# A change to a kernel

A Trainium2 kernel in Tile for eight cores. Each change is traced through the code before it is run; then its result is given, and at the end why.

## The inputs

From the reference program:

~~~python
D_MODEL = 2048
BATCH = 1
SEQ = 256
DEPTH = 1
CHUNK = 64
M_WIDTH = D_MODEL // 2
R_WIDTH = D_MODEL - M_WIDTH
M_HEADS = 4
M_HEAD_DIM = M_WIDTH // M_HEADS
R_BLOCKS = 8
R_BLOCK_DIM = R_WIDTH // R_BLOCKS
CONV_WIDTH = 4
LRU_C = 8.0
N_GROUPS = 4
EXPERTS_PER_GROUP = 8
N_EXPERTS = N_GROUPS * EXPERTS_PER_GROUP
TOP_K = 2
D_EXPERT = D_MODEL // 4
MOE_BLOCK = 128
EPS = 1e-6
IN_SPLITS = [M_WIDTH, M_WIDTH, M_WIDTH, M_WIDTH, M_HEADS, M_HEADS, R_WIDTH, R_WIDTH]
IN_WIDTH = sum(IN_SPLITS)
kernel_name = 'hybrid_mlstm_rglru_hmoe_block'
_first_inputs = setup_float32
_narrow_inputs = setup_float32
~~~

The reference program's inputs, by name, type and shape, before any split over the cores:

~~~text
x: bfloat16 [1, 256, 2048]
c: bfloat16 [1, 2048]
w_ada: bfloat16 [1, 2048, 12288]
b_ada: bfloat16 [1, 12288]
w_in: bfloat16 [1, 2048, 6152]
b_gates: bfloat16 [1, 8]
conv_qk: bfloat16 [1, 4, 2048]
mh_norm_g: bfloat16 [1, 1024]
lru_conv_w: bfloat16 [1, 4, 1024]
lru_conv_b: bfloat16 [1, 1024]
w_lru_a: bfloat16 [1, 8, 128, 128]
b_lru_a: bfloat16 [1, 1024]
w_lru_x: bfloat16 [1, 8, 128, 128]
b_lru_x: bfloat16 [1, 1024]
lru_lambda: bfloat16 [1, 1024]
lru_norm_g: bfloat16 [1, 1024]
w_out: bfloat16 [1, 2048, 2048]
w_group: bfloat16 [1, 2048, 4]
b_group: bfloat16 [1, 4]
w_router: bfloat16 [1, 2048, 32]
b_router: bfloat16 [1, 32]
w_e_gate: bfloat16 [1, 32, 2048, 512]
w_e_up: bfloat16 [1, 32, 2048, 512]
w_e_down: bfloat16 [1, 32, 512, 2048]
final_g: bfloat16 [2048]
~~~

## The kernel

This version passes the check below. Parts that the changes do not touch are left out, as marked.

~~~python
import numpy as np
from contextlib import ExitStack
from concourse import bass, mybir
BF = mybir.dt.bfloat16
F32 = mybir.dt.float32
I32 = mybir.dt.int32
OP = mybir.AluOpType
AF = mybir.ActivationFunctionType
AX = mybir.AxisListType
A4 = ("core_a", "core_b")
A8 = ("core_a", "core_b", "hbm")
ALL = [list(range(8))]
EPS = 1e-6
LN64 = 4.1588830833596715
def input_shard_spec():
    return {
        "mh_norm_g": (None, A4),
        "lru_conv_w": (None, None, A4),
        "lru_conv_b": (None, A4),
        "b_lru_a": (None, A4),
        "b_lru_x": (None, A4),
        "lru_lambda": (None, A4),
# ... lines 23 to 30 left out
def kernel(tc, ins, outs):
    nc = tc.nc
    V, S, G, T, Y = nc.vector, nc.scalar, nc.gpsimd, nc.tensor, nc.sync
    NU = 5
    NF = 12
# ... lines 36 to 47 left out
    with tc.sbuf_pool(name="cst", bufs=1) as cst, tc.sbuf_pool(name="wring", bufs=11) as wring, \
            tc.sbuf_pool(name="big", bufs=3) as big, tc.sbuf_pool(name="sm", bufs=2) as sm, \
            tc.psum_pool(name="pa", bufs=4) as pa, tc.psum_pool(name="pb", bufs=4) as pb:
        def bank(pool=pb):
            return pool.tile([128, 512], F32, name="bank")
        def wtile():
            return wring.tile([128, 4096], BF, name="w")
        def bigt(dt=BF):
            return big.tile([128, 4096], BF, name="bigt")
        cT = cst.tile([128, 16], BF, name="cT")
        S.dma_start(out=cT[:], in_=ins["c"][0].rearrange("(p a) -> p a", a=16))
        x_sb = big.tile([128, 2, 2048], BF, name="bigt")
# ... lines 60 to 65 left out
        ag1 = cst.tile([128, 8, 4], F32, name="ag1")
        agh = cst.tile([128, 8, 7], F32, name="agh")
        yall = cst.tile([128, 8, 2, 256], BF, name="yall")
        x1all = cst.tile([128, 8, 2, 256], BF, name="x1all")
        lgall = cst.tile([128, 8, 2, 37], F32, name="lgall")
        rs = yall
        fin = x1all
        fss = cst.tile([128, 8, 2], F32, name="fss")
        stream = []
        def dep(inst, other, sync=False):
            tc.add_manual_dep(inst.ins, other.ins.name, mybir.DependencyInfo(mybir.DependencyClass.Sync if sync else mybir.DependencyClass.NoSync, mybir.DependencyReason.DATA), reason="order")
        def bulk1(out, in_, free=False, **kw):
            if free:
                Y.dma_start(out=out, in_=in_, **kw)
                return
            d = Y.dma_start(out=out, in_=in_, **kw)
            if len(stream) >= 4:
                dep(d, stream[-4], True)
            stream.append(d)
        def bulk(out, in_, split, n=4, **kw):
            for q in range(n):
                if split == 1 and out.shape[1] == 2 and n == 4:
                    o, i = out[:, q // 2, (q % 2) * 1024:(q % 2 + 1) * 1024], in_[:, q // 2, (q % 2) * 1024:(q % 2 + 1) * 1024]
                else:
                    w = out.shape[1] // n
                    o, i = out[:, q * w:(q + 1) * w], in_[:, q * w:(q + 1) * w]
                bulk1(o, i, **kw)
        def table(name, after):
            p = S.preload_act_table_set(name)
            if after is not None:
                dep(p, after)
            return p
        brow2 = cst.tile([2, 256], BF, name="brow2")
        prow = cst.tile([14, 256], BF, name="prow")
        cq = ins["conv_qk"][0].rearrange("j (g c) -> j g c", g=2)
        Y.dma_start(out=prow[0:4, :], in_=cq[:, 0, bass.ds(h4 * 256, 256)])
        idf = cst.tile([128, 128], F32, name="idf")
        G.memset(idf[:], 0.0)
        G.affine_select(out=idf[:], in_=idf[:], compare_op=OP.not_equal, fill=1.0, base=0, pattern=[[-1, 128]], channel_multiplier=1)
        brow = cst.tile([6, 256], BF, name="brow")
# ... lines 106 to 113 left out
        def load_ada(s):
            t = wtile()
            v = t[:].rearrange("p (a c) -> p a c", c=256)
            bulk(v, wav[:, :, s, bass.ds(pid, 1), :].rearrange("p a r c -> p a (r c)"), 8)
            wada[s] = v
        load_ada(1)
        load_ada(0)
        wr = cst.tile([128, 2, 36], BF, name="wr")
        bg = cst.tile([1, 8], BF, name="bg")
        brt = cst.tile([1, 36], BF, name="brt")
        fgr = cst.tile([1, 256], BF, name="fgr")
        G.dma_start(out=fgr[:], in_=ins["final_g"][:].unsqueeze(0))
        wlr = cst.tile([128, 2, 2, 128], BF, name="wlr")
        oh = cst.tile([128, 192], F32, name="oh")
        xsh = cst.tile([128, 2, 256], BF, name="xsh")
        wiv = ins["w_in"][0].rearrange("(a p) c -> p a c", p=128)
        c0 = par * 4104
        def load_in(c, cond=None, n=4):
            t = wtile()
            v = t[:].rearrange("p (a c) -> p a c", c=256)
            kw = dict(n=n) if cond is None else dict(cond=cond, n=n, free=True)
            bulk(v, wiv[:, :, bass.ds(c, 256)], 8, **kw)
            return v
# ... lines 137 to 139 left out
        wg = cst.tile([128, 16, 8], BF, name="wg")
        Y.dma_start(out=wg[:], in_=wiv[:, :, 4096:4104])
        ohr = cst.tile([1, 192], F32, name="ohr")
# ... lines 143 to 155 left out
        w15 = cst.tile([128, 2, 256], BF, name="w15")
# ... lines 157 to 192 left out
        idb = cst.tile([128, 128], BF, name="idb")
        V.tensor_copy(idb[:], idf[:])
        onef = cst.tile([128, 128], F32, name="onef")
        V.memset(onef[:], 1.0)
        zrow = cst.tile([1, 128], BF, name="zrow")
        V.memset(zrow[:], 0.0)
        oneb = cst.tile([128, 256], BF, name="oneb")
        V.memset(oneb[:], 1.0)
        e6 = cst.tile([6, 6, 2], BF, name="e6")
        V.memset(e6[:], 0.0)
        V.tensor_copy(e6[:, :, 0], idf[0:6, 0:6])
        upf = cst.tile([128, 128], F32, name="upf")
        G.affine_select(out=upf[:], in_=onef[:], compare_op=OP.is_ge, fill=0.0, base=0, pattern=[[1, 128]], channel_multiplier=-1)
        G.tensor_copy(xsh[:], x_sb[:, :, bass.ds(pid * 256, 256)])
        sub = cst.tile([128, 128], BF, name="sub")
        G.affine_select(out=sub[:], in_=oneb[:, 0:128], compare_op=OP.is_gt, fill=0.0, base=0, pattern=[[1, 128]], channel_multiplier=-1)
        neg = cst.tile([128, 128], F32, name="neg")
        V.tensor_scalar(neg[:], upf[:], -1e30, 1e30, OP.mult, OP.add)
        iot = cst.tile([128, 256], BF, name="iot")
        G.iota(iot[:], pattern=[[1, 256]], base=1, channel_multiplier=0, allow_small_or_imprecise_dtypes=True)
        epst = cst.tile([128, 3], F32, name="epst")
# ... lines 214 to 217 left out
        def rsq(out, ssum, scale, tb=None):
            i = S.activation(out, ssum, AF.Ln, bias=eps, scale=scale)
            if tb is not None:
                dep(i, tb)
            return S.activation(out, out, AF.Exp, scale=-0.5)
        with tc.collective(replica_groups=ALL, sems=11, shared_outs=[ag1[:], agh[:], yall[:], x1all[:], lgall[:], fss[:]]) as cc:
            ct = sm.tile([128, 16], F32, name="ct")
# ... lines 225 to 228 left out
            cs = sm.tile([128, 16], F32, name="cs")
            V.tensor_tensor(cs[:], ct[:], cT[:], OP.mult)
            chl = cst.tile([128, 16, 2], BF, name="chl")
            V.tensor_copy(chl[:, :, 0], cs[:])
            V.tensor_tensor(chl[:, :, 1], cs[:], chl[:, :, 0], OP.subtract)
            mod = cst.tile([128, 6, 2], F32, name="mod")
# ... lines 235 to 247 left out
            ss = cst.tile([128, 3], F32, name="ss")
            rst = cst.tile([128, 2], F32, name="rst")
            sq = big.tile([128, 2, 2048], BF, name="bigt")
# ... lines 251 to 261 left out
            for g in range(4):
                pt = bank(pa)
                pv = pt[:].bitcast(BF).rearrange("p (a t c) -> p a t c", a=4, t=2)
                for k in range(4):
                    for t in range(2):
                        i = T.transpose(pv[:, k, t, :], xn[:, t, (4 * g + k) * 128:(4 * g + k + 1) * 128], idb[:])
                        if lastT is not None:
                            dep(i, lastT)
# ... lines 270 to 279 left out
            my1 = cst.tile([128, 4], F32, name="my1")
# ... lines 281 to 285 left out
            pc = cst.tile([128, 2, 14], F32, name="pc")
            ptp = bank()
            for i in range(2):
                lastP = T.transpose(ptp[:].bitcast(BF)[:, i * 14:(i + 1) * 14], prow[:, i * 128:(i + 1) * 128], idb[0:14, 0:14])
                dep(lastP, lastT)
                lastT = lastP
            V.tensor_copy(pc[:].rearrange("p i c -> p (i c)"), ptp[:].bitcast(BF)[:, 0:28])
            warm = bank()
            for _ in range(9):
                i = T.matmul(warm[:, 0:256], idb[:], xT[:, 0], start=True, stop=True)
                dep(i, lastT)
                lastT = i
            p = bank()
            ohb = cst.tile([1, 192], BF, name="ohb")
# ... lines 300 to 304 left out
            dg = mx.tile([128, 2, 2, 4, 128], BF, name="dg")
            for k in range(2):
                for i in range(2):
                    for j in range(4):
                        G.tensor_scalar(dg[:, k, i, j], idb[:], pc[:, i, 4 * k + j:4 * k + j + 1], None, OP.mult)
            rawA = mx.tile([128, 2, 259], BF, name="rawA")
            rawB = mx.tile([128, 2, 259], BF, name="rawB")
# ... lines 312 to 322 left out
            ls = cst.tile([128, 2], F32, name="ls")
            lab = sm.tile([128, 2], F32, name="lab")
# ... lines 325 to 343 left out
            def conv(k, raw, p, after=None):
                for i in range(2):
                    for j in range(4):
                        m = T.matmul(p[:, i * 256:(i + 1) * 256], dg[:, k, i, j, :], raw[:, i, j:j + 256], start=(j == 0), stop=(j == 3))
                        if after is not None:
                            dep(m, after)
                            after = None
                return m
# ... lines 352 to 359 left out
            ysend = cst.tile([128, 2, 256], BF, name="ysend")
            payh = cst.tile([128, 7], F32, name="payh")
            G.memset(payh[:], 0.0)
            gm = mx.tile([128, 2, 2, 4], F32, name="gm")
            V.tensor_tensor(gm[:].rearrange("p t k c -> p (t k) c"), gp[:, 0:16].rearrange("p (t c) -> p t c", c=4),
                            oh[:, 32:36].unsqueeze(1).broadcast_to([128, 4, 4]), OP.mult)
            gif = mx.tile([128, 2, 2], F32, name="gif")
            V.tensor_reduce(gif[:].rearrange("p t k -> p (t k)"), gm[:].rearrange("p t k c -> p (t k) c"), AX.X, OP.add)
            ig, fg = gif[:, :, 0], gif[:, :, 1]
            lf = mx.tile([128, 2], F32, name="lf")
            ab = mx.tile([128, 2], F32, name="ab")
# ... lines 371 to 376 left out
            lfb = mx.tile([128, 2, 128], F32, name="lfb")
# ... lines 378 to 380 left out
            def cums(after):
                dep(T.matmul(fp[:, 0:1], upf[:], lf[:, 0:1], start=True, stop=True), after)
                T.matmul(fp[:, 1:2], onef[:], lf[:, 0:1], start=True, stop=False)
                T.matmul(fp[:, 1:2], upf[:], lf[:, 1:2], start=False, stop=True)
                T.matmul(fp[:, 256:384], lfb[:, 0], upf[:], start=True, stop=True)
                T.matmul(fp[:, 384:512], lfb[:, 0], onef[:], start=True, stop=False)
                return T.matmul(fp[:, 384:512], lfb[:, 1], upf[:], start=False, stop=True)
            m = inproj(wB, rawB, m, cums)
            xr = mx.tile([128, 2, 256], F32, name="xr")
            xrb = mx.tile([128, 2, 256], BF, name="xrb")
# ... lines 391 to 393 left out
            ac = mx.tile([128, 2], F32, name="ac")
            V.tensor_tensor(ac[:], ig, fp[:, 0:2], OP.subtract)
            acb = mx.tile([128, 2], F32, name="acb")
            V.tensor_scalar(acb[:], ac[:], -LN64, None, OP.add)
            dgA = mx.tile([128, 2, 128], F32, name="dgA")
            for t in range(2):
                V.tensor_scalar(dgA[:, t], idf[:], ac[:, t:t + 1], None, OP.mult)
            wrf = cst.tile([128, 2, 36], F32, name="wrf")
            G.tensor_copy(wrf[:], wr[:])
            b8 = cst.tile([1, 36], F32, name="b8")
            G.tensor_scalar(b8[:], brt[:], 0.125, None, OP.mult)
            with tc.If(evn) as cnd:
# ... lines 406 to 408 left out
                zer = mx.tile([128, 256], F32, name="zer")
                V.memset(zer[:], 0.0)
                M = mx.tile([128, 256], F32, name="M")
                V.tensor_tensor_scan(M[:], ap[:, 0:256], zer[:], 0.0, OP.max, OP.max)
                X = mx.tile([128, 3, 128], F32, name="X")
# ... lines 414 to 416 left out
                E = mx.tile([128, 3, 128], F32, name="E")
                dep(S.activation(E[:, 0:2], X[:, 0:2], AF.Exp, bias=acb[:, 0:1], scale=-1.0), tb)
                S.activation(E[:, 2], X[:, 2], AF.Exp, bias=acb[:, 1:2], scale=-1.0)
                emb = mx.tile([128, 256], F32, name="emb")
# ... lines 421 to 425 left out
                for k, p in enumerate((cvA, cvB)):
                    th = mx.tile([128, 512], F32, name=f"th{k}")
                    lastk = S.activation(th[:], p[:], AF.Tanh, scale=0.5)
                    dep(lastk, tb)
                    qt = mx.tile([128, 2, 256], BF, name=f"qk{k}")
# ... lines 431 to 433 left out
                va = mx.tile([128, 2, 256], BF, name="va")
# ... lines 435 to 448 left out
                P = mx.tile([128, 3, 128], BF, name="P")
                V.tensor_tensor(P[:].rearrange("p a c -> p (a c)"), sp[:, 0:384], E[:].rearrange("p a c -> p (a c)"), OP.mult)
                og = mx.tile([128, 2, 256], F32, name="og")
                gh = mx.tile([128, 2], F32, name="gh")
                V.tensor_scalar(gh[:], pc[:, :, 8], 0.5, None, OP.mult)
                def oproj(i, lo, hi, p, after):
                    for a in range(lo, hi):
                        m = T.matmul(p[:, 0:256], wD[:, a, i * 128:(i + 1) * 128], hnT[:, a], start=(a == 0), stop=(a == 15))
                        if after is not None:
                            dep(m, after)
                            after = None
                    return m
# ... lines 461 to 466 left out
                den = mx.tile([128, 256], F32, name="den")
                d2 = mx.tile([128, 256], BF, name="d2")
# ... lines 469 to 474 left out
                nsq = mx.tile([128, 2, 256], BF, name="nsq")
# ... lines 476 to 484 left out
                for i in range(2):
                    m_ = T.matmul(sn[:, 0:256], oneb[:, 0:128], nsq[:, i], start=(i == 0), stop=False)
                    if i == 0:
                        dep(m_, m)
                m = T.matmul(sn[:, 0:256], idb[:], d2[:], start=False, stop=True)
                ng = mx.tile([128, 2, 256], F32, name="nog")
                for i in range(2):
# ... lines 492 to 509 left out
            with cnd.Else():
                hb = mx.tile([128, 2, 2], F32, name="hb")
# ... lines 512 to 514 left out
                for k in range(2):
                    p = bank()
                    tt = mx.tile([128, 2, 256], F32, name=f"tg{k}")
# ... lines 518 to 532 left out
                aa = mx.tile([128, 2, 256], F32, name="og")
# ... lines 534 to 536 left out
                ge = mx.tile([128, 2, 256], F32, name="th0")
                gq = mx.tile([128, 2, 256], F32, name="th1")
                V.scalar_tensor_tensor(gq[:], gr, 0.044715, gr, OP.mult, OP.mult)
                V.scalar_tensor_tensor(gq[:], gq[:], 1.0, gr, OP.add, OP.mult)
                tl_ = mx.tile([128, 2, 256], F32, name="tl")
# ... lines 542 to 558 left out
                ysq = mx.tile([128, 2, 256], BF, name="nsq")
                sp = bank()
                rr = mx.tile([128, 2, 256], F32, name="nog")
# ... lines 562 to 583 left out
            sc2 = cst.tile([128, 2], F32, name="sc2")
            V.tensor_scalar(sc2[:], mod[:, 4, :], 1.0, None, OP.add)
            wsc = cst.tile([128, 2, 36], F32, name="wsc")
# ... lines 587 to 589 left out
            xshT = cst.tile([128, 2, 256], F32, name="xshT")
            pxt = bank()
            for i in range(2):
                for t in range(2):
                    m = T.transpose(pxt[:].bitcast(BF)[:, i * 256 + t * 128:i * 256 + (t + 1) * 128], xsh[:, t, i * 128:(i + 1) * 128], idb[:])
                    dep(m, lastT)
                    lastT = m
            V.tensor_copy(xshT[:].rearrange("p i c -> p (i c)"), pxt[:].bitcast(BF)[:, 0:512])
            warm = bank()
            for _ in range(7):
                m = T.matmul(warm[:], idb[:], hnT[:, 0:2].rearrange("p a c -> p (a c)"), start=True, stop=True)
                dep(m, lastT)
                lastT = m
            cc.wait_inc(cc.sems[1], inc, acquire=[yall[:]])
            x1T = cst.tile([128, 2, 256], F32, name="x1T")
            x1b = cst.tile([128, 2, 256], BF, name="x1b")
            sqT = lt.tile([128, 2, 256], F32, name="sqT", bufs=1)
            xsT = lt.tile([128, 2, 256], BF, name="xsT", bufs=1)
            pay = cst.tile([128, 2, 37], F32, name="pay")
# ... lines 609 to 632 left out
            for t in range(2):
                for i in range(2):
                    m_ = T.transpose(p2[:].bitcast(BF)[:, t * 256 + i * 128:t * 256 + (i + 1) * 128], xsT[:, i, t * 128:(t + 1) * 128], idb[:])
                    dep(m_, m)
                    m = m_
# ... lines 638 to 641 left out
            x1 = lt.tile([128, 2, 256], BF, name="x1", bufs=1)
            gfb = lt.tile([128, 512], F32, name="gfb", bufs=1)
            fgb_t = lt.tile([128, 256], BF, name="fgb", bufs=1)
            g2b, fgb = gfb[:, 0:256], fgb_t[:]
            g2c = cst.tile([128, 2], F32, name="g2c")
            G.tensor_copy(g2c[:], agh[:, bass.ds(h4 * 2 + 1, 1), bass.ds(par * 2 + 3, 2)].rearrange("p o c -> p (o c)"))
            g2d = cst.tile([128, 2], F32, name="g2d")
# ... lines 649 to 651 left out
            for t in range(2):
                for i in range(2):
                    m_ = T.transpose(p[:, (t * 2 + i) * 128:(t * 2 + i + 1) * 128], x1T[:, i, t * 128:(t + 1) * 128], idf[:])
                    dep(m_, m)
                    m = m_
            S.copy(x1[:].rearrange("p t c -> p (t c)"), p[:])
            dgt = lt.tile([128, 2, 128], F32, name="dgt", bufs=1)
            for i in range(2):
                G.tensor_scalar(dgt[:, i], idf[:], g2c[:, i:i + 1], None, OP.mult)
            lbc = lt.tile([36, 1], F32, name="lbc", bufs=1)
            V.tensor_reduce(lbc[:], agh[0:36, :, 2:3].rearrange("p r c -> p c r"), AX.X, OP.add)
            lbb = lt.tile([36, 128], F32, name="lbb", bufs=1)
# ... lines 664 to 668 left out
            lb = lt.tile([128, 36], F32, name="lb", bufs=1)
            S.copy(lb[:], p[:, 0:36])
            warm = bank()
            for _ in range(9):
                m_ = T.matmul(warm[:], idb[:], hnT[:, 0:2].rearrange("p a c -> p (a c)"), start=True, stop=True)
                dep(m_, m)
                m = m_
            P8 = [bank(pa) for _ in range(4)] + [bank() for _ in range(4)]
            rot = [0]
            def nxt():
                rot[0] += 1
                return P8[5 + rot[0] % 3]
            cc.wait_inc(cc.sems[4], incl, acquire=[lgall[:]])
            lg = lt.tile([128, 2, 37], F32, name="lg", bufs=1)
            V.tensor_reduce(lg[:].rearrange("p t c -> p (t c)"), lgall[:].rearrange("p r t c -> p (t c) r"), AX.X, OP.add)
            r2 = cst.tile([128, 2], F32, name="r2")
            rsq(r2[:], lg[:, :, 36], 1.0 / 2048, tbr)
            L = lt.tile([128, 2, 36], F32, name="L", bufs=1)
            lgb = lt.tile([128, 2], BF, name="lgb", bufs=1)
            V.tensor_copy(lgb[:], lg[:, :, 36])
            wm = nxt()
            for _ in range(16):
                T.matmul(wm[0:2, 0:256], lgb[:], iot[:], start=True, stop=True)
            for t in range(2):
                V.scalar_tensor_tensor(L[:, t], lg[:, t, 0:36], r2[:, t:t + 1], lb[:], OP.mult, OP.add)
            gx = lt.tile([128, 2], F32, name="gx", bufs=1)
            V.tensor_reduce(gx[:], L[:, :, 0:4], AX.X, OP.max)
            ge = lt.tile([128, 2, 4], F32, name="gexp", bufs=1)
            V.tensor_tensor(ge[:], L[:, :, 0:4], gx[:].unsqueeze(2).broadcast_to([128, 2, 4]), OP.subtract)
            pen = lt.tile([128, 2, 4], F32, name="pen", bufs=1)
            V.tensor_scalar(pen[:], ge[:], 0.0, -1e30, OP.is_lt, OP.mult)
            S.activation(ge[:], ge[:], AF.Exp)
            Lm = lt.tile([128, 2, 4, 8], F32, name="Lm", bufs=1)
            for t in range(2):
                V.tensor_tensor(Lm[:, t], L[:, t, 4:36].rearrange("p (g e) -> p g e", g=4), pen[:, t].unsqueeze(2).broadcast_to([128, 4, 8]), OP.add)
            m8 = lt.tile([128, 2, 8], F32, name="m8", bufs=1)
            for t in range(2):
                V.max(m8[:, t], Lm[:, t].rearrange("p g e -> p (g e)"))
            sel = lt.tile([128, 2, 32], F32, name="sel", bufs=1)
            selb = lt.tile([128, 2, 32], BF, name="selb", bufs=1)
            for t in range(2):
                V.tensor_scalar(sel[:, t], Lm[:, t].rearrange("p g e -> p (g e)"), m8[:, t, 1:2], None, OP.is_ge)
            V.tensor_copy(selb[:], sel[:])
            pp = nxt()
            T.matmul(pp[:, 0:32], sub[:], selb[:, 0], start=True, stop=True)
            T.matmul(pp[:, 32:64], oneb[:, 0:128], selb[:, 0], start=True, stop=False)
            T.matmul(pp[:, 32:64], sub[:], selb[:, 1], start=False, stop=True)
            T.matmul(pp[:, 64:96], oneb[:, 0:128], selb[:, 0], start=True, stop=False)
            T.matmul(pp[:, 64:96], oneb[:, 0:128], selb[:, 1], start=False, stop=True)
            wm = nxt()
            for i in range(2):
                T.matmul(wm[:, i * 128:(i + 1) * 128], onef[:], dgt[:, i], start=True, stop=True)
            T.matmul(wm[:, 256:512], oneb[0:1, 0:128], fgr[:], start=True, stop=True)
            lg2 = wm
            wm = nxt()
            for _ in range(4):
                T.matmul(wm[0:64, 0:256], selb[:].rearrange("p t e -> p (t e)"), iot[:], start=True, stop=True)
            psel = lt.tile([128, 2, 32], F32, name="psel", bufs=1)
            V.scalar_tensor_tensor(psel[:].rearrange("p t e -> p (t e)"), pp[:, 0:64], 1.0, sel[:].rearrange("p t e -> p (t e)"), OP.add, OP.mult)
            ps_ = lt.tile([128, 2, 6], F32, name="ps_", bufs=1)
            ws = lt.tile([128, 2, 6], F32, name="ws", bufs=1)
            t8 = lt.tile([128, 2, 8], F32, name="t8", bufs=1)
# ... lines 731 to 733 left out
            Sel = lt.tile([128, 6, 2, 128], BF, name="Sel", bufs=1)
            Wsl = lt.tile([128, 6, 2, 128], BF, name="Wsl", bufs=1)
            def select(j, after=None):
                for t in range(2):
                    i = V.tensor_scalar(Sel[:, j, t], iot[:, 0:128], ps_[:, t, j:j + 1], r2[:, t:t + 1], OP.is_equal, OP.mult)
                    if after is not None:
                        dep(i, after)
                return i
            lsel = select(0)
            t32 = lt.tile([128, 2, 32], F32, name="t32", bufs=1)
            oh32 = oh[:, 140:172].unsqueeze(1).broadcast_to([128, 2, 32])
            cnt = lt.tile([128, 32], F32, name="cnt", bufs=1)
            dep(V.tensor_copy(cnt[:], pp[:, 64:96]), lsel)
            fi = lt.tile([1, 16], F32, name="fi", bufs=1)
            tk = lt.tile([1, 2, 32], F32, name="tk", bufs=1)
# ... lines 749 to 754 left out
            ci0 = cst.tile([1, 2], I32, name="ci0")
            lci0 = V.tensor_copy(ci0[:], fi[:, 0:2])
            big_ = lt.tile([128, 32], F32, name="big_", bufs=1)
            i = V.tensor_scalar(big_[:], cnt[:], 128.0, None, OP.is_gt)
            dep(i, lci0)
            ne = lt.tile([128, 32], F32, name="ne", bufs=1)
            V.scalar_tensor_tensor(ne[:], cnt[:], 0.0, oh[:, 76:108], OP.is_gt, OP.mult)
            V.tensor_tensor(ne[:], ne[:], big_[:], OP.add)
            cum = lt.tile([128, 32], F32, name="cum", bufs=1)
            V.tensor_tensor_scan(cum[:], onef[:, 0:32], ne[:], 0.0, OP.mult, OP.add)
            beg = lt.tile([128, 32], F32, name="beg", bufs=1)
            V.tensor_tensor(beg[:], cum[:], ne[:], OP.subtract)
            qq = lt.tile([128, NU], F32, name="qq", bufs=1)
# ... lines 768 to 770 left out
            def perU(a, p=128):
                return a.unsqueeze(1).broadcast_to([p, NU, 32])
            U = lt.tile([128, NU, 32], F32, name="U", bufs=1)
            kk = lt.tile([128, NU, 32], F32, name="kk", bufs=1)
# ... lines 775 to 778 left out
            U = lt.tile([128, 4, 32], F32, name="U4", bufs=1)
# ... lines 780 to 782 left out
            ci = cst.tile([1, 16], I32, name="ci")
            ti = lt.tile([1, 4, 32], F32, name="ti", bufs=1)
# ... lines 785 to 790 left out
            dep(i, lci)
            V.tensor_tensor(kk[:], kk[:], perU(oh[:, 108:140]), OP.add)
            off = lt.tile([128, NU], F32, name="off", bufs=1)
            V.tensor_tensor(kk[:], kk[:], Uk[:], OP.mult)
            V.tensor_reduce(off[:], kk[:], AX.X, OP.add)
            V.tensor_tensor(off[:, 2:3], off[:, 2:3], off[:, 3:4], OP.add)
            V.tensor_copy(off[:, 3:4], off[:, 4:5])
            tj = lt.tile([1, 4, 32], F32, name="tj", bufs=1)
            V.tensor_tensor(tj[:], U[0:1, 0:4], cnt[0:1, :].unsqueeze(1).broadcast_to([1, 4, 32]), OP.mult)
            V.tensor_reduce(fi[:, 2:6], tj[:], AX.X, OP.add)
            V.tensor_tensor(fi[:, 2:6], fi[:, 2:6], off[0:1, 0:4], OP.subtract)
            V.tensor_scalar(fi[:, 2:6], fi[:, 2:6], 32.0, 128.0, OP.max, OP.min)
            ci2 = cst.tile([1, 4], I32, name="ci2")
            lci2 = V.tensor_copy(ci2[:], fi[:, 2:6])
            eid = Y.value_load(ci[0:1, 8:9], min_val=0, max_val=31)
            later = []
            def more():
                later.append(Y.value_load(ci[0:1, 12:13], min_val=0, max_val=1))
                later.append(Y.value_load(ci[0:1, 9:10], min_val=0, max_val=31))
            wexu = [load_whole(eid, mid=more)]
            wexu.append(load_whole(later[1], later[0] > 0))
            nhY = Y.value_load(ci[0:1, 13:14], min_val=0, max_val=2)
            wexh = []
            for u in range(2):
                eid = Y.value_load(ci[0:1, 10 + u:11 + u], min_val=0, max_val=31)
                wexh.append(load_half(eid, nhY > u, 2))
            nm = lt.tile([128, 2], F32, name="nm", bufs=1)
            V.tensor_scalar(nm[:], m8[:, :, 0], -1.0, None, OP.mult)
            Pe = lt.tile([128, 2, 32], F32, name="Pe", bufs=1)
            es = lt.tile([128, 2], F32, name="es", bufs=1)
            gs = lt.tile([128, 2], F32, name="gs", bufs=1)
            dep(V.tensor_reduce(gs[:], ge[:], AX.X, OP.add), lsel)
            for t in range(2):
                lastexp = S.activation(Pe[:, t], Lm[:, t].rearrange("p g e -> p (g e)"), AF.Exp, bias=nm[:, t:t + 1])
                i = V.scalar_tensor_tensor(Pe[:, t], sel[:, t], 1.0, Pe[:, t], OP.mult, OP.mult, accum_out=es[:, t:t + 1])
                dep(i, lsel)
            tbs = table("silu_and_others", lastexp)
            S.copy(gfb[:], lg2[:])
            G.tensor_copy(fgb, gfb[:, 256:512])
            V.tensor_tensor(es[:], es[:], gs[:], OP.mult)
            V.reciprocal(es[:], es[:])
            for t in range(2):
                V.tensor_scalar(Pe[:, t], Pe[:, t], es[:, t:t + 1], None, OP.mult)
            cc.wait_inc(cc.sems[3], inc, acquire=[x1all[:]])
            acc = lt.tile([128, 2, 2048], BF, name="acc", bufs=1)
            snd_t = lt.tile([128, 4096], BF, name="snd", bufs=1)
            yl = lt.tile([128, 2, 2048], BF, name="yl", bufs=1)
            pcl = lt.tile([128, 2, 2, 128], BF, name="pcl", bufs=1)
            regs = {}
            def shape_of(j):
                src = ci0[0:1, j:j + 1] if j < 2 else ci2[0:1, j - 2:j - 1]
                cv = T.value_load(src, min_val=32, max_val=128)
                rg = T.shape_register(3 + j % 2)
                regs[j] = (rg, T.move_shape([rg], [[(1, cv)]]))
            def dmm(j, o, l, rr_, **kw):
                if j < 0:
                    return T.matmul(o, l, rr_, **kw)
                rg, mv = regs[j]
                m = T.matmul(o.shape_from_register(rg), l, rr_.shape_from_register(rg), **kw)
                tc.add_manual_dep(m.ins, mv.ins.name, mybir.DependencyInfo(mybir.DependencyClass.NoSync, mybir.DependencyReason.DATA), reason="shape")
                return m
            def evict(o, p, c):
                if c % 2:
                    return V.tensor_copy(o, p[:])
                return S.copy(o, p[:])
            def gather(j):
                xg_t = bigt()
                xg = xg_t[:, 0:2048].rearrange("p (a c) -> p a c", c=128)
                for g in range(4):
                    p = P8[g]
                    for k in range(4):
                        a = 4 * g + k
                        for t in range(2):
                            dmm(j or -1, p[:, k * 128:(k + 1) * 128], x1all[:, a // 2, t, a % 2 * 128:(a % 2 + 1) * 128], Sel[:, j, t, :], start=(t == 0), stop=(t == 1))
                    if g == 3 and j == 0:
                        wm = nxt()
                        for _ in range(12):
                            T.matmul(wm[:, 0:256], idb[:], hnT[:, 0], start=True, stop=True)
                        shape_of(0)
                        shape_of(1)
                    bias = agh[:, 2 * g:2 * g + 2, 0:2]
                    if g == 2 or (g == 0 and j):
                        last = V.tensor_tensor(xg[:, 4 * g:4 * g + 4].rearrange("p (r i) c -> p r i c", i=2), p[:].rearrange("p (r i c) -> p r i c", i=2, c=128),
                                               bias.unsqueeze(3).broadcast_to([128, 2, 2, 128]), OP.add)
                    else:
                        for k in range(4):
                            S.activation(xg[:, 4 * g + k], p[:, k * 128:(k + 1) * 128], AF.Identity, bias=agh[:, 2 * g + k // 2, k % 2:k % 2 + 1])
                return xg, last
            def slotT(j, out, pt):
                for t in range(2):
                    T.transpose(pt[:].bitcast(BF)[:, t * 128:(t + 1) * 128], Wsl[:, j, t, :], idb[:])
                V.tensor_copy(out.rearrange("p t c -> p (t c)"), pt[:].bitcast(BF)[:, 0:256])
            def addacc(c, t):
                p = nxt()
                for b in range(2):
                    T.matmul(p[:], pcl[:, b, t, :], yl[:, b, c * 512:(c + 1) * 512], start=(b == 0), stop=(b == 1))
                evict(acc[:, t, c * 512:(c + 1) * 512], p, t)
            def fold(b, c, t):
                p = nxt()
                o = acc[:, t, c * 512:(c + 1) * 512]
                T.matmul(p[:], pcl[:, b, t, :], yl[:, b, c * 512:(c + 1) * 512], start=True, stop=True)
                V.tensor_tensor(o, o, p[:], OP.add)
            def preload(c):
                T.matmul(P8[c][:], idb[:], acc[:, 0, c * 512:(c + 1) * 512], start=True, stop=False)
            def expert(j, wg_, nh, wd):
                if j >= 3:
                    xgs[j] = gather(j)
                xg, last = xgs[j]
                b = (0, 1, 0, 0, 1, 1)[j]
                ct_ = [(c, t) for c in range(4) for t in range(2)]
                work = []
                if j < 2:
                    work = [lambda: slotT(j, pcl[:, b], nxt())]
                elif j == 2:
                    work = [lambda c=c, t=t: addacc(c, t) for c, t in ct_]
                elif j != 4:
                    work = [lambda c=c, t=t: fold(b, c, t) for c, t in ct_]
                hh = lt.tile([128, 4, 128], BF, name="hh")
                for w_ in work[:3 if j == 3 else 0]:
                    w_()
                work = work[3 if j == 3 else 0:]
                for k in range(2):
                    p = P8[3 + k]
                    T.matmul(p[:, 0:nh * 128], zrow[:], zrow[:].unsqueeze(1).broadcast_to([1, nh, 128]), start=True, stop=False)
                    for a in range(16):
                        for ht in range(nh):
                            dmm(j, p[:, ht * 128:(ht + 1) * 128], wg_(k, a)[:, ht * 128:(ht + 1) * 128], xg[:, a, :], start=False, stop=(a == 15 and ht == nh - 1))
                        if a % 4 == 3 and len(work) > (2 if j >= 2 else 0):
                            work.pop(0)()
                    if k == 0:
                        si = lt.tile([128, 512], F32, name="si", bufs=1)
                        dep(S.activation(si[:, 0:nh * 128], p[:, 0:nh * 128], AF.Silu), tbs)
                    else:
                        for q in range(nh // 2):
                            last = V.tensor_tensor(hh[:, 2 * q:2 * q + 2].rearrange("p h c -> p (h c)"), si[:, q * 256:(q + 1) * 256], p[:, q * 256:(q + 1) * 256], OP.mult)
                for w_ in work:
                    w_()
                if j == 1:
                    shape_of(2)
                if j < 2:
                    xgs[j + 1] = gather(j + 1)
                else:
                    slotT(j, pcl[:, b], P8[3])
                ps4 = P8[5:8] + P8[4:5]
                for ht in range(nh):
                    for c in range(4):
                        T.matmul(ps4[c][:], hh[:, ht, :], wd(ht)[:, c * 512:(c + 1) * 512], start=(ht == 0), stop=(ht == nh - 1))
                    if j == 3:
                        for c in {0: (0, 1), 1: (2,), 2: (3,), 3: ()}[ht]:
                            preload(c)
                if j == 0:
                    late(last)
                    wsel(1)
                    select(2, last)
                elif j < 3:
                    for n in {1: (2, 3), 2: (4, 5)}[j]:
                        wsel(n)
                        if n > 2:
                            select(n, last)
                for c in range(4):
                    evict(yl[:, b, c * 512:(c + 1) * 512], ps4[c], c)
                return last
            dep(V.tensor_tensor(t32[:], psel[:], oh32, OP.mult), lsel)
            V.tensor_reduce(ps_[:, :, 1:2], t32[:], AX.X, OP.add)
            V.tensor_tensor(t8[:], Pe[:, :, 0:8], oh8, OP.mult)
            V.tensor_reduce(ws[:, :, 0:1], t8[:], AX.X, OP.add)
            V.tensor_tensor(t32[:], Pe[:], oh32, OP.mult)
            V.tensor_reduce(ws[:, :, 1:2], t32[:], AX.X, OP.add)
            def wsel(j):
                for t in range(2):
                    V.tensor_scalar(Wsl[:, j, t], iot[:, 0:128], ps_[:, t, j:j + 1], ws[:, t, j:j + 1], OP.is_equal, OP.mult)
            wsel(0)
            nw = nc.values_load(ci[0:1, 12:13], min_val=0, max_val=1)
            nh_ = nc.values_load(ci[0:1, 13:14], min_val=0, max_val=2)
            def late(last):
                for t in range(2):
                    tm = lt.tile([128, 4, 32], F32, name="tm", bufs=2)
                    i = V.tensor_tensor(tm[:], U[:], psel[:, t].unsqueeze(1).broadcast_to([128, 4, 32]), OP.mult)
                    dep(i, lci2)
                    dep(i, last)
                    V.tensor_reduce(ps_[:, t, 2:6], tm[:], AX.X, OP.add)
                    V.tensor_tensor(ps_[:, t, 2:6], ps_[:, t, 2:6], off[:, 0:4], OP.subtract)
                for t in range(2):
                    tw = lt.tile([128, 4, 32], F32, name="tm", bufs=2)
                    V.tensor_tensor(tw[:], U[:], Pe[:, t].unsqueeze(1).broadcast_to([128, 4, 32]), OP.mult)
                    V.tensor_reduce(ws[:, t, 2:6], tw[:], AX.X, OP.add)
            xgs = {0: gather(0)}
            select(1, xgs[0][1])
            last = expert(0, lambda k, a: wex0[2 * k + a // 8][:, a % 8], 4, lambda ht: wex0[4 + ht // 2][:, ht % 2])
            expert(1, lambda k, a: wex1[k][:, a], 2, lambda ht: wex1[2][:, ht])
            def whole(u):
                wu = wexu[u]
                if u:
                    shape_of(u + 2)
                expert(u + 2, lambda k, a: wu[2 * k + a // 8][:, a % 8], 4, lambda ht: wu[4 + ht // 2][:, ht % 2])
            def half(u):
                wu = wexh[u]
                shape_of(u + 4)
                expert(u + 4, lambda k, a: wu[k][:, a], 2, lambda ht: wu[2][:, ht])
            whole(0)
            with tc.If(nw > 0) as cw:
                whole(1)
            with cw.Else():
                for c in range(4):
                    preload(c)
            def final(nb):
                banks = P8[0:4] + P8[5:8] + P8[4:5]
                def ident(t, c):
                    T.matmul(banks[t * 4 + c][:], idb[:], acc[:, t, c * 512:(c + 1) * 512], start=True, stop=False)
                def place(t, c, first):
                    p = banks[t * 4 + c]
                    for b in range(nb):
                        T.matmul(p[:], pcl[:, b, t, :], yl[:, b, c * 512:(c + 1) * 512], start=(first and b == 0), stop=(b == nb - 1))
                    o = snd_t[:, t * 2048 + c * 512:t * 2048 + (c + 1) * 512]
                    if first:
                        V.tensor_tensor(o, p[:], acc[:, t, c * 512:(c + 1) * 512], OP.add)
                    else:
                        evict(o, p, c)
                if nb > 1:
                    for c in range(4):
                        ident(0, c)
                place(0, 0, False)
                place(0, 1, False)
                ident(1, 0)
                place(0, 2, False)
                place(0, 3, False)
                place(1, 0, False)
                place(1, 1, True)
                ident(1, 2)
                place(1, 2, False)
                place(1, 3, True)
                for _ in range(9):
                    T.matmul(P8[0][:, 0:256], idb[:], snd_t[:, 0:256], start=True, stop=True)
            with tc.If(nh_ < 1) as cnd:
                final(1)
            with cnd.Else():
                half(0)
                with tc.If(nh_ > 1):
                    half(1)
                final(2)
            incr = []
            for t in range(2):
                incr.append(cc.remote_dma_broadcast_einops(rs[:, :, t, :], snd_t[:, t * 2048:(t + 1) * 2048], remote_sem=cc.sems[5 + t], rearrange="R p (S c) -> S p R c"))
            zb = cst.tile([128, 2, 256], BF, name="zb")
            zs = cst.tile([128, 2], F32, name="zs")
            ob = big.tile([128, 2, 2048], BF, name="bigt")
            ov = outs[0][0].rearrange("(t p) c -> p t c", p=128)
            incs = []
            for t in range(2):
                cc.wait_inc(cc.sems[5 + t], incr[t], acquire=[rs[:, :, t, :]])
                p = nxt()
                for r in range(8):
                    T.matmul(p[:, 0:256], idb[:], rs[:, r, t, :], start=(r == 0), stop=(r == 7))
                z = lt.tile([128, 256], BF, name="z")
                V.tensor_tensor(z[:], p[:, 0:256], g2b, OP.mult)
                V.tensor_tensor(z[:], z[:], x1[:, t], OP.add)
                dmp = lt.tile([128, 256], BF, name="dmp", bufs=1)
                lastz = S.activation(dmp[:], z[:], AF.Square, accum_out=zs[:, t:t + 1])
                if t == 0:
                    tbf = table("natural_log_exp_and_others", lastz)
                else:
                    dep(lastz, tbf)
                V.tensor_tensor(zb[:, t], z[:], fgb, OP.mult)
                inc2 = cc.remote_dma_broadcast_einops(fss[:, :, t:t + 1], zs[:, t:t + 1], remote_sem=cc.sems[9 + t], repeat="R p t -> S p R t")
                inc = cc.remote_dma_broadcast_einops(fin[:, :, t, :], zb[:, t], remote_sem=cc.sems[7 + t], repeat="R p c -> S p R c")
                incs.append((inc, inc2))
            frs = []
            for t in range(2):
                cc.wait_inc(cc.sems[9 + t], incs[t][1], acquire=[fss[:, :, t:t + 1]])
                fs = lt.tile([128, 1], F32, name="fs")
                V.tensor_reduce(fs[:], fss[:, :, t], AX.X, OP.add)
                fr = lt.tile([128, 1], F32, name="fr")
                rsq(fr[:], fs[:], 1.0 / 2048, tbf)
                cc.wait_inc(cc.sems[7 + t], incs[t][0], acquire=[fin[:, :, t, :]])
                o8 = ob[:, t].rearrange("p (r c) -> p r c", r=8)
                S.mul(o8[:, 6:8], fin[:, 6:8, t, :], fr[:])
                V.tensor_scalar(o8[:, 0:4], fin[:, 0:4, t, :], fr[:], None, OP.mult)
                Y.dma_start(out=ov[:, t, 0:1024], in_=ob[:, t, 0:1024])
                V.tensor_scalar(o8[:, 4:6], fin[:, 4:6, t, :], fr[:], None, OP.mult)
                (S if t else Y).dma_start(out=ov[:, t, 1024:2048], in_=ob[:, t, 1024:2048])
            lts.close()
~~~

## The check

Each version is built for the chip and then run in the instruction-level simulator with its race detector on. The run must end, and the outputs must be finite and agree with the reference within bounds. A version can fail by a data race, a semaphore race, a deadlock, NaN or inf, wrong values, a read of memory that it has not written, or a refusal by the build. The simulator fills memory that was never written with NaN and refuses most reads of bytes that still belong to an earlier tile. Tile gives a tile its slot at its first write; tiles of one tag take their slots in the order in which the code first writes them, while other ready work may be reordered; a deadlock over slots is found when the kernel is built. The race detector takes semaphore waits and drains, with what follows from them, as order. Queue order serves between TensorE's matmuls and transposes, except in the row-tile case below; on another engine it does not order a compute instruction's write after an earlier compute instruction's read, whatever the distance. It also counts as data races, when nothing orders them, two engines on one PSUM bank and 32-partition quadrant, reads included; two matmuls from different row tiles of one tiling mode into one bank and quadrant; and two Pool instructions in which different Q7 cores both read or both write the same 16 partitions, the cores being counted from each operand's start partition. A wait on an engine's compute instruction covers its earlier compute instructions. Most reads of SBUF or PSUM bytes last written under another tensor's name are refused, padding included.

## Change 1, to the kernel above

~~~diff
--- before.py
+++ after.py
@@ -988,11 +988,6 @@
                 shape_of(u + 4)
                 expert(u + 4, lambda k, a: wu[k][:, a], 2, lambda ht: wu[2][:, ht])
             whole(0)
-            with tc.If(nw > 0) as cw:
-                whole(1)
-            with cw.Else():
-                for c in range(4):
-                    preload(c)
             def final(nb):
                 banks = P8[0:4] + P8[5:8] + P8[4:5]
                 def ident(t, c):
@@ -1019,15 +1014,23 @@
                 ident(1, 2)
                 place(1, 2, False)
                 place(1, 3, True)
-                for _ in range(9):
+                for _ in range(3):
                     T.matmul(P8[0][:, 0:256], idb[:], snd_t[:, 0:256], start=True, stop=True)
-            with tc.If(nh_ < 1) as cnd:
+            with tc.If(nw > nh_) as cnd:
+                whole(1)
                 final(1)
             with cnd.Else():
-                half(0)
-                with tc.If(nh_ > 1):
-                    half(1)
-                final(2)
+                with tc.If(nw > 0):
+                    whole(1)
+                with tc.If(nh_ < 1) as cn2:
+                    for c in range(4):
+                        preload(c)
+                    final(1)
+                with cn2.Else():
+                    half(0)
+                    with tc.If(nh_ > 1):
+                        half(1)
+                    final(2)
             incr = []
             for t in range(2):
                 incr.append(cc.remote_dma_broadcast_einops(rs[:, :, t, :], snd_t[:, t * 2048:(t + 1) * 2048], remote_sem=cc.sems[5 + t], rearrange="R p (S c) -> S p R c"))
@@ -1038,12 +1041,16 @@
             incs = []
             for t in range(2):
                 cc.wait_inc(cc.sems[5 + t], incr[t], acquire=[rs[:, :, t, :]])
-                p = nxt()
-                for r in range(8):
-                    T.matmul(p[:, 0:256], idb[:], rs[:, r, t, :], start=(r == 0), stop=(r == 7))
                 z = lt.tile([128, 256], BF, name="z")
-                V.tensor_tensor(z[:], p[:, 0:256], g2b, OP.mult)
-                V.tensor_tensor(z[:], z[:], x1[:, t], OP.add)
+                ps_z = [nxt(), nxt()]
+                hv = [slice(q * 128, (q + 1) * 128) for q in range(2)]
+                for q in range(2):
+                    for r in range(8):
+                        T.matmul(ps_z[q][:, 0:128], idb[:], rs[:, r, t, hv[q]], start=(r == 0), stop=(r == 7))
+                for q in range(2):
+                    V.tensor_tensor(z[:, hv[q]], ps_z[q][:, 0:128], g2b[:, hv[q]], OP.mult)
+                for q in range(2):
+                    V.tensor_tensor(z[:, hv[q]], z[:, hv[q]], x1[:, t, hv[q]], OP.add)
                 dmp = lt.tile([128, 256], BF, name="dmp", bufs=1)
                 lastz = S.activation(dmp[:], z[:], AF.Square, accum_out=zs[:, t:t + 1])
                 if t == 0:
~~~

### Trace

1. Hunks in order.
 - Hunk 1 removes the separate block `with tc.If(nw > 0) as cw: whole(1)` and its Else with `preload(c)`. It touches P8[0:4], `acc`, the weight tiles `wexu[1]`, and the control structure.
 - Hunk 2 cuts the dummy matmuls at the end of `final` from 9 to 3 (P8[0], `snd_t`). It then builds one outer `If(nw > nh_)` holding `whole(1); final(1)`. Its Else nests `If(nw > 0): whole(1)`, then `If(nh_ < 1)` with `preload` and `final(1)`, else `half(0)`, optionally `half(1)`, and `final(2)`. Tag "w" of `wring` (bufs=11), shape registers, `xgs`, `yl`, `pcl`, `acc` and `snd_t` are involved.
 - Hunk 3 splits the cross-core sum into two column halves: `ps_z = [nxt(), nxt()]`, `hv`, and two multiplies and two adds into `z`.

2. Branch arithmetic. The range of `nw` is 0..1 and of `nh_` is 0..2.
 - (1,0): `nw > nh_` holds, so `whole(1)` and `final(1)` run.
 - (0,0): Else, no whole, `nh_ < 1`, so `preload` and `final(1)` run.
 - (0,1) and (0,2): Else, halves, `final(2)`.
 - (1,1) and (1,2): Else, `whole(1)`, halves, `final(2)`.
 These are the same expert sequences as before. Only the preloads for (0,1) and (0,2) disappear.

3. Does every path into `place(0, c, False)` have an open group in P8[c]? With nb=1, `place` issues start=False on the bank. At (1,0) the preload comes from expert 3: `for c in {0: (0, 1), 1: (2,), 2: (3,), 3: ()}[ht]: preload(c)`, which covers c=0..3. At (0,0) it comes from the explicit loop. With nb=2, `for c in range(4): ident(0, c)` issues start=True itself. A dropped preload at (0,1) is harmless, because expert 4's gather issues start=True on P8[0:4] itself. The values hold.

4. Is tracing `whole(1)` twice harmful to Python state? `shape_of(3)` runs in each copy and rewrites `regs[3]` just before its use. `xgs[3] = gather(3)` is rebuilt in each copy. `rot` only picks among the fixed tiles P8[5:8]. Each copy is self-contained, so the second trace carries nothing wrong over.

5. Do weight tiles still get slots? The pool is `tc.sbuf_pool(name="wring", bufs=11)` and each tile is `wring.tile([128, 4096], BF, name="w")`, so there are 11 slots under one tag.
 - A whole expert reads `wu[2 * k + a // 8][:, a % 8]` for k in 0..1 and a in 0..15, i.e. indices 0..3, each 8 × 512 = 4096 elements. It also reads `wu[4 + ht // 2][:, ht % 2]`, indices 4 and 5, each 2 × 2048 = 4096. That is 6 full tiles.
 - A half reads `wu[k][:, a]`, 16 × 256 = 4096, twice, and `wu[2][:, ht]`, 2 × 2048 = 4096. That is 3 full tiles.
 The bodies of `load_whole` and `load_half` are partly left out. The view sizes match exactly one `wtile()` each.

6. When are they written? All loads stand before the branches: `wexu = [load_whole(eid, mid=more)]`, `wexu.append(load_whole(later[1], later[0] > 0))`, then `wexh.append(load_half(eid, nhY > u, 2))` for u=0,1. They are conditional on data but traced outside any `tc.If`, so the scheduler must give each a slot at that write whatever the run-time values.

7. Slot sequence, counting from `wex0`: `wex0` is tiles 0–5, `wex1` 6–8, `wexu[0]` 9–14, `wexu[1]` 15–20, `wexh[0]` 21–23, `wexh[1]` 24–26. With 11 slots, and the tiles here last read in this same order, tile n needs tiles up to n−11 released.
 - Tile 11 needs tile 0, released during expert 0.
 - Tile 20 needs tile 9, released by `whole(0)`, which remains outside the Ifs.
 - Tile 25 needs tile 14, the last tile of `whole(0)`.
 - Tile 26 needs tile 15, the first tile of `wexu[1]`.

8. Before the change, tile 15's readers sat in the stand-alone `If(nw > 0)` block. After that block closed the tile was released, tile 26's load was placed, and the next block `If(nh_ < 1)` read it in `half(1)`. The ring of 11 sufficed because these were two blocks with a gap between them.

9. After the change, can tile 26's load be placed? Its reader, `half(1)`, lies inside the outer block's Else, so the load must precede that block. Tile 15's last reader, the `whole(1)` under `with tc.If(nw > 0):`, lies inside the same Else, and another copy lies in the If arm. Tile 15 can therefore be released only within or after the outer block. An If is scheduled as one discrete unit: nothing outside may be interleaved with its contents, so the load cannot slip between `whole(1)` and `half(1)`. The outer block waits on load 26, load 26 waits on the slot of tile 15, and tile 15's release waits on the outer block. In sum form, 6 + 3 + 3 = 12 tiles must be resident at entry against 11 slots.

10. Could another slot serve? At entry tiles 15–25 hold all 11, and every one of them is read inside the block. Releasing everything earlier than tile 15 is already assumed. Only a third half tile drawn from another pool would remove the cycle. `big` has 3 slots of the same size, but those carry `x_sb`, `sq`, the gathered tokens and `ob`, and no printed line draws a weight from it.

11. Hunk 3: `nxt()` gives P8[5 + rot % 3], so two successive calls give different banks. Each half's sum opens with start=(r == 0) over columns 0:128 of its own bank. Every 128-column half of `z` is written before `S.activation(dmp[:], z[:], AF.Square, ...)`. `g2b[:, hv[q]]` and `x1[:, t, hv[q]]` are in range, and each Vector multiply has one PSUM input, `ps_z[q]`, as the Trainium skill permits. `cc.wait_inc(... acquire=[rs[:, :, t, :]])` still precedes the matmuls. Nothing fails here.

12. Fewer dummies in `final`: `T.matmul(P8[0][:, 0:256], ...)` three times only keeps TensorE busy. The result is never read, and the bank's reader and writer dependencies are tracked as usual.

13. Weighing. The branch logic and the split sum hold. The one fault found is the slot cycle: 12 weight tiles needed across one indivisible block with 11 slots. It does not depend on data or schedule and would be met while the kernel is built, before any simulation. The only doubt is the unprinted lines of the loaders. The forecast is a deadlock over `wring` slots.

Verdict before the run: it deadlocks (chance of passing: 7 in 100).

### Result

The version deadlocked.

~~~text
concourse.bass_interp.DeadlockException: Deadlock detected!
Tile w_1442 (needed by I-1443, InstDMACopy from kernel.py::81) is waiting for a slot of tag 'w' (without tag= or offset=, a tile's tag is its name) of pool 'wring' (bufs=11); all of that tag's slots are held by w_1370, w_1375, w_1380, w_1385, w_1390, w_1395, w_1418, w_1421, w_1424, w_1436, w_1439.
If the tiles on a line above must be live at the same time, raise bufs= for their tag or give some of them another tag.
Core 0, ins I-1444, InstDMACopy from kernel.py::81 deadlocked waiting for instruction I-1443, InstDMACopy from kernel.py::81 to start in instruction I-1444
Core 0, ins I-2142, BassTileConditionalBlock from kernel.py::1019 deadlocked waiting for instruction I-1443, InstDMACopy from kernel.py::81 to complete in instruction I-2142
Core 0, ins I-2142, BassTileConditionalBlock from kernel.py::1019 deadlocked waiting for instruction I-1444, InstDMACopy from kernel.py::81 to complete in instruction I-2142
Core 0, ins I-2987, InstRemoteDMABroadcastHostgenTriggerAnt from kernel.py::1036 deadlocked waiting for instruction I-2637, InstTensorCopy from kernel.py::855 to complete in instruction I-2987
Core 0, ins I-2987, InstRemoteDMABroadcastHostgenTriggerAnt from kernel.py::1036 deadlocked waiting for instruction I-2379, InstTensorCopy from kernel.py::854 to complete in instruction I-2987
Core 0, ins I-2987, InstRemoteDMABroadcastHostgenTriggerAnt from kernel.py::1036 deadlocked waiting for instruction I-2644, InstTensorCopy from kernel.py::854 to complete in instruction I-2987
Core 0, ins I-2987, InstRemoteDMABroadcastHostgenTriggerAnt from kernel.py::1036 deadlocked waiting for instruction I-2377, InstTensorCopy from kernel.py::855 to complete in instruction I-2987
Core 0, ins I-2987, InstRemoteDMABroadcastHostgenTriggerAnt from kernel.py::1036 deadlocked waiting for instruction I-2963, InstTensorCopy from kernels/ti
~~~

## Trying a fix

Steps 9 and 10 found it. w_1370 to w_1395 are wexu[1], w_1418 to w_1424 wexh[0], w_1436 and w_1439 wexh[1]; w_1442 is the twelfth tile, and block I-2142 awaits its loads I-1443 and I-1444. snd_t, equal in shape and idle until final, can hold it.

~~~diff
--- before.py
+++ after.py
@@ -51,6 +51,8 @@
         def bank(pool=pb):
             return pool.tile([128, 512], F32, name="bank")
+        spare = []
         def wtile():
-            return wring.tile([128, 4096], BF, name="w")
+            t = spare.pop() if spare else None
+            return wring.tile([128, 4096], BF, name="w") if t is None else t
         def bigt(dt=BF):
             return big.tile([128, 4096], BF, name="bigt")
@@ -812,6 +814,9 @@
             nhY = Y.value_load(ci[0:1, 13:14], min_val=0, max_val=2)
             wexh = []
+            snd_t = lt.tile([128, 4096], BF, name="snd", bufs=1)
             for u in range(2):
                 eid = Y.value_load(ci[0:1, 10 + u:11 + u], min_val=0, max_val=31)
+                if u:
+                    spare.extend([snd_t, None, None])
                 wexh.append(load_half(eid, nhY > u, 2))
             nm = lt.tile([128, 2], F32, name="nm", bufs=1)
@@ -834,5 +839,4 @@
             cc.wait_inc(cc.sems[3], inc, acquire=[x1all[:]])
             acc = lt.tile([128, 2, 2048], BF, name="acc", bufs=1)
-            snd_t = lt.tile([128, 4096], BF, name="snd", bufs=1)
             yl = lt.tile([128, 2, 2048], BF, name="yl", bufs=1)
             pcl = lt.tile([128, 2, 2, 128], BF, name="pcl", bufs=1)
~~~

At the block's entry exactly 11 ring tiles stay resident, and whole(0) frees the slots they need. half(1) reads snd_t before final(2) overwrites it, and Tile orders those accesses. No bytes are added. The redirect assumes that load_half likely calls wtile() three times, its down-projection tile last. That unprinted body, and a fault hidden behind the deadlock in the nested arms, are the remaining risks; a pass is likely. Chance of passing: 80 in 100.

The patched version passed the check.

The pass confirms that taking one tile out of the ring breaks the slot cycle, for the check; the patched version was not run on a chip. It also bears out the guess at the left-out body of `load_half`, that it draws through `wtile()`. All the merged branches stay. The price is that `snd_t` takes its slot before the merged conditional block, not in `final`. A twelfth ring slot is another place, at 8 KiB more per partition; it was not tried, and the printed lines do not show whether it fits.

## Why change 1 failed

The rule that decides comes from the code and the message: Tile schedules a conditional block as one unit, so the slot of a tile loaded before the block and read inside it comes free only with the whole block. Before the change, `with tc.If(nw > 0) as cw:` closed before `with tc.If(nh_ < 1) as cnd:` opened, and the six tiles of `whole(1)` could be released between them.

On a chip. The build stops while the instructions are being ordered, so no program exists and nothing reaches a chip.

The trace in hindsight. The forecast was right, and step 9 decided it. Step 10 is too narrow where it says that only a half tile from another pool would remove the cycle: the patched version does draw one from another pool, `lt`, but the message offers a larger `bufs=` as well. Step 6 is too broad in calling all the loads conditional, since the printed `load_whole(eid, mid=more)` is passed no condition; the forecast does not rest on either point. Steps 5 to 7 rested on the left-out loader bodies; the message's holders, in groups of likely six, three and two, with `w_1442` as the twelfth tile, agree with the counts, and the deadlock itself removes the doubt of step 13 about the outcome. The split sum of step 11 and the three dummy matmuls of step 12 stay in the patched version, which passed.

To carry over. When separate conditional blocks are merged into one, add up every tile of a ring tag that any arm reads and that is loaded before the block; the sum must fit `bufs`, because none of those slots comes free until the block as a whole is placed.
